# A change to a kernel

A Trainium2 kernel in Tile. Each change is traced through the code before it is run; then its result is given, and at the end why.

## The inputs

From the reference program:

~~~python
D_MODEL = 1024
BATCH = 1
SEQ = 1024
DEPTH = 2
N_MIXERS = 2
N_CONV_LAYERS = (DEPTH + 1) // 2
N_ATTN_LAYERS = DEPTH // 2
WIDTH = D_MODEL
N_PROJ = 4
CONV_K = 3
N_DIFF_HEADS = 8
HEAD_DIM = 64
V_DIM = 2 * HEAD_DIM
N_MAPS = 2 * N_DIFF_HEADS
NUM_BUCKETS = 32
MAX_EXACT = NUM_BUCKETS // 2
REL_MAX_DIST = 128
Q_BLOCK = 128
RMS_EPS = 1e-6
kernel_name = "hybrid_shortconv_diffattn_trunk"
_drawn_inputs = setup_inputs
def setup_inputs(seed: int = 0) -> dict:
    key = jax.random.key(seed)
    ks = jax.random.split(key, 13)
    f32 = jnp.float32
    x = jax.random.normal(ks[0], (BATCH, SEQ, D_MODEL), f32)
    norm_g = 1.0 + 0.02 * jax.random.normal(ks[1], (DEPTH, D_MODEL), f32)
    w_in = jax.random.normal(ks[2], (DEPTH, D_MODEL, N_PROJ * WIDTH), f32) * D_MODEL ** -0.5
    w_out = jax.random.normal(ks[3], (DEPTH, WIDTH, D_MODEL), f32) * WIDTH ** -0.5
    conv_w = jax.random.normal(ks[4], (N_CONV_LAYERS, WIDTH, CONV_K), f32) * CONV_K ** -0.5
    lambda_q1 = 0.1 * jax.random.normal(ks[5], (N_ATTN_LAYERS, HEAD_DIM), f32)
    lambda_k1 = 0.1 * jax.random.normal(ks[6], (N_ATTN_LAYERS, HEAD_DIM), f32)
    lambda_q2 = 0.1 * jax.random.normal(ks[7], (N_ATTN_LAYERS, HEAD_DIM), f32)
    lambda_k2 = 0.1 * jax.random.normal(ks[8], (N_ATTN_LAYERS, HEAD_DIM), f32)
    subln_g = 1.0 + 0.02 * jax.random.normal(ks[9], (N_ATTN_LAYERS, V_DIM), f32)
    rel_bias = 0.5 * jax.random.normal(ks[10], (NUM_BUCKETS, N_MAPS), f32)
    final_g = 1.0 + 0.02 * jax.random.normal(ks[11], (D_MODEL,), f32)
    return {"x": x, "norm_g": norm_g, "w_in": w_in, "w_out": w_out, "conv_w": conv_w,
            "lambda_q1": lambda_q1, "lambda_k1": lambda_k1, "lambda_q2": lambda_q2,
            "lambda_k2": lambda_k2, "subln_g": subln_g, "rel_bias": rel_bias,
            "final_g": final_g}
def setup_inputs(seed=0):
    import zlib
    import numpy as np
    out = dict(_drawn_inputs(seed))
    spreads = {}
    factors = {'lambda_q1': 64.0,
     'lambda_q2': 3.051,
     'lambda_k2': 4.731,
     'subln_g': 21.768,
     'final_g': 8.003}
    for name, (base, spread) in spreads.items():
        noise = np.random.default_rng([zlib.crc32(name.encode()), seed]).standard_normal(out[name].shape)
        drawn = base * np.exp(spread * noise) if base else spread * noise
        out[name] = __import__('jax').numpy.asarray(drawn.astype(out[name].dtype))
    for name, factor in factors.items():
        out[name] = (out[name] * factor).astype(out[name].dtype)
    return out
~~~

## The kernel

This version passes the check below.

~~~python
import math
from contextlib import ExitStack
import numpy as np
import concourse.bass as bass
import concourse.tile as tile
from concourse import mybir
from concourse._compat import with_exitstack
from concourse.masks import make_identity
F32 = mybir.dt.float32
F32R = mybir.dt.float32r
F16 = mybir.dt.float16
BF16 = mybir.dt.bfloat16
I32 = mybir.dt.int32
AF = mybir.ActivationFunctionType
ALU = mybir.AluOpType
AX = mybir.AxisListType.X
PSUM = bass.MemoryType.PSUM
DRAM = bass.MemoryType.DRAM
P = 128
D = 1024
S = 1024
KC = D // P
NH = 8
HD = 64
NMAPS = 16
NBUCK = 32
EPS = 1e-6
LAM_INIT = 0.8 - 0.6 * math.exp(-0.3)
MASK = -3.0e38
STRIP = 384
class Ring:
    def __init__(self, pool, tags):
        self.pool, self.tags, self.n = pool, tags, 0
    def tile(self, shape, dtype, name):
        tag = self.tags[self.n % len(self.tags)]
        self.n += 1
        return self.pool.tile(shape, dtype, tag=tag, name=name)
@with_exitstack
def trunk(ctx: ExitStack, tc: tile.TileContext, a: dict, out: bass.AP):
    nc = tc.nc
    V, A, G, T = nc.vector, nc.scalar, nc.gpsimd, nc.tensor
    dma = nc.sync.dma_start
    def f(t):
        return t.bitcast(F32)
    const = ctx.enter_context(tc.tile_pool(name="const", bufs=1))
    xp = ctx.enter_context(tc.tile_pool(name="xp", bufs=KC))
    wp = ctx.enter_context(tc.tile_pool(name="wp", bufs=1))
    sl = ctx.enter_context(tc.tile_pool(name="sl", bufs=1))
    sm = ctx.enter_context(tc.tile_pool(name="sm", bufs=1))
    dram = ctx.enter_context(tc.tile_pool(name="dram", bufs=1, space=DRAM))
    psm = ctx.enter_context(tc.tile_pool(name="psm", bufs=3, space=PSUM))
    pss = ctx.enter_context(tc.tile_pool(name="pss", bufs=2, space=PSUM))
    psa = ctx.enter_context(tc.tile_pool(name="psa", bufs=1, space=PSUM))
    WARM = 10
    def ring(name, n):
        return Ring(sl, [f"{name}{i}" for i in range(n)])
    r_k, r_q, r_v, r_z = ring("k", 4), ring("q", 5), ring("v", 4), ring("z", 2)
    r_p1, r_p2, r_w = ring("pa", 5), ring("pb", 3), ring("w", 1)
    y_tags = r_k.tags + r_q.tags + r_v.tags + r_p2.tags
    free = r_z.tags + r_p1.tags + r_w.tags
    g_sb = const.tile([P, 2, KC], F32, name="g_sb")
    dma(out=g_sb, in_=a["norm_g"])
    ident = const.tile([P, P], F32, name="ident")
    ones_r = const.tile([P, P], F32R, name="ones_r")
    ones = f(ones_r)
    ones16 = const.tile([P, 1], BF16, name="ones16")
    neghalf = const.tile([P, KC], F32, name="neghalf")
    cw = const.tile([P, KC, 3], F32, name="cw")
    fg = const.tile([P, KC], F32, name="fg")
    gsub = const.tile([P, 1], F32, name="gsub")
    rcol = const.tile([P, KC], F32, name="rcol")
    r_bc = const.tile([P, S], F32, name="r_bc")
    def constants():
        make_identity(nc, ident)
        V.memset(neghalf, 1.0)
        V.tensor_copy(out=ones_r, in_=neghalf[:, 0:1].to_broadcast([P, P]))
        V.memset(ones16, 1.0)
        V.memset(neghalf, -0.5)
        dma(out=cw, in_=a["conv_w"])
        V.tensor_scalar(out=cw, in0=cw, scalar1=0.5, scalar2=None, op0=ALU.mult)
        dma(out=fg, in_=a["final_g"])
        dma(out=gsub, in_=a["subln_g"])
        V.tensor_scalar(out=gsub, in0=gsub, scalar1=0.5 * (1.0 - LAM_INIT), scalar2=None, op0=ALU.mult)
    zero = sl.tile([P, 512], F16, tag=free[0], name="zero")
    V.memset(zero, 0.0)
    warm = psa.tile([P, 512], F32, tag="av", name="warm")
    for i in range(WARM):
        T.matmul(warm, lhsT=zero[:, :P], rhs=zero, start=True, stop=True)
    def unit(src, dst=None, raw=None, gain=None):
        wr = wp.tile([P, D], F32, tag="wr", bufs=1, name="wr") if raw is None else raw
        dma(out=wr, in_=src)
        wh, wl = dst or [wp.tile([P, D], F32R, tag=t, bufs=2, name=t) for t in ("wh", "wl")]
        with tc.high_priority():
            if gain is None:
                A.activation(out=wh, in_=wr, func=AF.Copy)
                G.tensor_tensor(out=wl, in0=wr, in1=f(wh), op=ALU.subtract)
            else:
                A.activation(out=wh, in_=wr, func=AF.Copy, scale=gain)
                V.scalar_tensor_tensor(out=wl, in0=wr, scalar=gain, in1=f(wh), op0=ALU.mult, op1=ALU.subtract)
        return wh, wl
    def mm3(ps, wh, wl, rh, rl, ranges, ks=range(KC)):
        for k in ks:
            s = slice(k * P, (k + 1) * P)
            for w, r in ((wh, rh), (wh, rl), (wl, rh)):
                for o, t, n in ranges:
                    T.matmul(ps[:, o:o + n], lhsT=w[:, s], rhs=r[k][:, t:t + n],
                             start=(k == 0 and r is rh and w is wh), stop=(k == KC - 1 and w is wl))
    HALF = (slice(0, 512), slice(512, 1024))
    FULL = ((0, 0, 512), (512, 512, 512))
    def new_x():
        xh = [xp.tile([P, S], F32R, tag="xh", name=f"xh{k}") for k in range(KC)]
        xl = [xp.tile([P, S], F32R, tag="xl", name=f"xl{k}") for k in range(KC)]
        return xh, xl
    def bf16_parts(sq, r1, r2, engs):
        def upper(t):
            return t.bitcast(BF16).rearrange("p (n two) -> p n two", two=2)[:, :, 1]
        engs[0].tensor_tensor(out=r1, in0=sq, in1=upper(sq), op=ALU.subtract)
        engs[1].tensor_tensor(out=r2, in0=r1, in1=upper(r1), op=ALU.subtract)
        return upper(sq), upper(r1), r2
    def col_sums(parts, n):
        cps = psa.tile([P, 512], F32, tag="av", name="cps")
        one = ones[:, 0:1] if parts[0].dtype == F32 else ones16
        for b in range(n):
            for i, part in enumerate(parts):
                T.matmul(cps[:, b:b + 1], lhsT=part[:, b * P:(b + 1) * P], rhs=one,
                         start=(i == 0), stop=(i == len(parts) - 1))
        return cps[:, :n]
    def norm_cols(sqs, n, rdst, tmp=None):
        if tmp:
            for sq in sqs[1:]:
                V.tensor_tensor(out=sqs[0], in0=sqs[0], in1=sq, op=ALU.add)
            sqs = bf16_parts(sqs[0], *tmp, (V, V))
        cps = col_sums(sqs, n)
        ms = const.tile([P, KC], F32, tag="ms", bufs=1, name="ms")
        V.tensor_scalar(out=ms[:, :n], in0=cps, scalar1=1.0 / D, scalar2=EPS, op0=ALU.mult, op1=ALU.add)
        G.tensor_tensor(out=rdst, in0=ms[:, :n], in1=neghalf[:, :n], op=ALU.pow)
    def spread(r, tiles, eng):
        n = r.shape[-1]
        rh = const.tile([P, 2, 4], F32R, tag="rh", bufs=2, name="rh")
        rh, rl = rh[:, 0, :n], rh[:, 1, :n]
        eng.tensor_copy(out=rh, in_=r)
        eng.tensor_tensor(out=rl, in0=r, in1=f(rh), op=ALU.subtract)
        for src, dg in zip((rh, rl), tiles):
            eng.tensor_tensor(out=dg, in0=ident.unsqueeze(1).to_broadcast([P, n, P]),
                              in1=f(src).unsqueeze(2).to_broadcast([P, n, P]), op=ALU.mult)
    def rows(tiles, n, at=None):
        pool, tag = at or (psa, "av")
        bps = pool.tile([P, 512], F32, tag=tag, name="bps")
        for i, dg in enumerate(tiles):
            T.matmul(bps[:, :n * P], lhsT=ones_r, rhs=dg.rearrange("p a b -> p (a b)"), start=(i == 0), stop=(i == 1))
        return bps[:, :n * P]
    def norm_rows(rsrc, dst, n, tags):
        for b0 in range(0, n, 4):
            nb = min(4, n - b0)
            dgs = sl.tile([P, 2, nb, P], F32R, tag=tags[b0 // 4 % len(tags)], name="dg")
            dgs = dgs[:, 0], dgs[:, 1]
            spread(rsrc[:, b0:b0 + nb], dgs, V)
            bps = rows(dgs, nb, (psm, "mm") if b0 else None)
            if dst is not None:
                A.activation(out=dst[:, b0 * P:(b0 + nb) * P], in_=bps, func=AF.Copy)
        return bps
    x2d = dram.tile([KC, P, S], F32, name="x2d")
    rrd = dram.tile([NH, 2, 512], F32, name="rrd")
    yd = dram.tile([NH, 2, P, 512], F32, name="yd")
    stripd = dram.tile([NMAPS, STRIP], F32, name="stripd")
    t_r2, t_acc, t_sq, t_v, t_xr, t_t = free[0], free[1], free[2], free[3], free[4:6], free[6:8]
    r_xr, r_t = Ring(sl, t_xr), Ring(sl, t_t)
    xh, xl = new_x()
    w3 = [(sl.tile([P, D], F32R, tag=y_tags[7 + 3 * u], name="w3h"),
           sl.tile([P, D], F32R, tag=y_tags[8 + 3 * u], name="w3l"),
           sl.tile([P, D], F32, tag=y_tags[9 + 3 * u], name="w3r")) for u in range(3)]
    ps3 = [[(pss.tile([P, 1024], F32, tag="sc", name="big"), FULL)],
           [(pss.tile([P, 1024], F32, tag="sc", name="big"), FULL)],
           [(psm.tile([P, 512], F32, tag="mm", name="mm"), ((0, 0, 512),)),
            (psm.tile([P, 512], F32, tag="mm", name="mm"), ((0, 512, 512),))]]
    acc = sl.tile([P, S], F32, tag=t_acc, name="acc")
    xrs = {}
    def pieces(k):
        return HALF if k == 0 else (slice(0, S),)
    def load_x(k):
        xrs[k] = r_xr.tile([P, S], F32, name="xr")
        for s in pieces(k):
            dma(out=xrs[k][:, s], in_=a["xT"][k][:, s])
    def split_x(k):
        xr = xrs.pop(k)
        for s in pieces(k):
            V.tensor_scalar(out=xh[k][:, s], in0=xr[:, s], scalar1=g_sb[:, 0, k:k + 1], scalar2=None, op0=ALU.mult)
            V.scalar_tensor_tensor(out=xl[k][:, s], in0=xr[:, s], scalar=g_sb[:, 0, k:k + 1], in1=f(xh[k])[:, s],
                                   op0=ALU.mult, op1=ALU.subtract)
        if k == 0:
            A.activation(out=acc, in_=xr, func=AF.Square)
            return
        sq = sl.tile([P, S], F32, tag=t_sq, name="sq")
        A.activation(out=sq, in_=xr, func=AF.Square)
        G.tensor_tensor(out=acc, in0=acc, in1=sq, op=ALU.add)
    for k2 in range(0, KC, 2):
        s2 = slice(k2 * P, (k2 + 2) * P)
        for u, (wh, wl, wr) in enumerate(w3):
            dma(out=wr[:, s2], in_=a["w_in0"][u][:, s2])
            if u == 0:
                load_x(k2)
        load_x(k2 + 1)
        for u, (wh, wl, wr) in enumerate(w3):
            A.activation(out=wh[:, s2], in_=wr[:, s2], func=AF.Copy)
            G.tensor_tensor(out=wl[:, s2], in0=wr[:, s2], in1=f(wh)[:, s2], op=ALU.subtract)
        for k in (k2, k2 + 1):
            split_x(k)
            for (wh, wl, _), pts in zip(w3, ps3):
                for pt, rng in pts:
                    mm3(pt, wh, wl, xh, xl, rng, ks=(k,))
        if k2 == 0:
            constants()
    with tc.high_priority(offset=100):
        norm_cols([acc], KC, rcol, (r_xr.tile([P, S], F32, name="r1"), r_xr.tile([P, S], BF16, name="r2")))
        norm_rows(rcol, r_bc, KC, [t_acc, t_xr[0]])
    r2 = sl.tile([P, S], F32, tag=t_r2, name="r2")
    V.tensor_tensor(out=r2, in0=r_bc, in1=r_bc, op=ALU.mult)
    yh = [sl.tile([P, S], F32R, tag=y_tags[2 * k], name=f"yh{k}") for k in range(KC)]
    yl = [sl.tile([P, S], F32R, tag=y_tags[2 * k + 1], name=f"yl{k}") for k in range(KC)]
    for c in range(KC):
        ps = {}
        for gi, gname in enumerate("cuzb"):
            if c == 0 and gi < 3:
                ps[gname] = [pt[:, o:o + 512] for pt, rng in ps3[gi] for o, _, _ in rng]
            else:
                wh, wl = unit(a["w_in0"][4 * c + gi])
                pt = pss.tile([P, 1024], F32, tag="sc", name="big")
                mm3(pt, wh, wl, xh, xl, FULL)
                ps[gname] = [pt[:, s] for s in HALF]
            if gname == "c":
                crs = []
                for i, s in enumerate(HALF):
                    cr = sm.tile([P, 512], F32, tag="hi", bufs=2, name="cr")
                    if c == 0:
                        A.activation(out=cr, in_=ps["c"][i], func=AF.Copy)
                    else:
                        V.tensor_tensor(out=cr, in0=ps["c"][i], in1=r2[:, s], op=ALU.mult)
                    crs.append(cr)
            elif gname == "u":
                v = sl.tile([P, S], F32, tag=t_v, name="v")
                for i, s in enumerate(HALF):
                    V.tensor_tensor(out=v[:, s], in0=ps["u"][i], in1=crs[i], op=ALU.mult)
                if c == 0:
                    V.tensor_tensor(out=v, in0=v, in1=r2, op=ALU.mult)
                t = r_t.tile([P, S], F32, name="t")
                G.tensor_scalar(out=t, in0=v, scalar1=cw[:, c, 2:3], scalar2=0.0, op0=ALU.mult, op1=ALU.add)
                for j in (1, 2):
                    V.scalar_tensor_tensor(out=t[:, j:], in0=v[:, :S - j], scalar=cw[:, c, 2 - j:3 - j],
                                           in1=t[:, j:], op0=ALU.mult, op1=ALU.add)
            elif gname == "z":
                zs = []
                for i, s in enumerate(HALF):
                    zr = sm.tile([P, 512], F32, tag="lo", bufs=2, name="zr")
                    V.tensor_tensor(out=zr, in0=ps["z"][i], in1=r_bc[:, s], op=ALU.mult)
                    th = sm.tile([P, 512], F32, tag=("dgh", "dgl")[i], name="th")
                    A.activation(out=th, in_=zr, func=AF.Tanh, scale=0.5)
                    V.scalar_tensor_tensor(out=th, in0=th, scalar=1.0, in1=zr, op0=ALU.add, op1=ALU.mult)
                    G.tensor_tensor(out=th, in0=th, in1=r_bc[:, s], op=ALU.mult)
                    zs.append(th)
                for i, s in enumerate(HALF):
                    G.tensor_tensor(out=t[:, s], in0=t[:, s], in1=zs[i], op=ALU.mult)
            else:
                for i, s in enumerate(HALF):
                    V.tensor_tensor(out=t[:, s], in0=ps["b"][i], in1=t[:, s], op=ALU.mult)
                A.activation(out=yh[c], in_=t, func=AF.Copy)
                V.tensor_tensor(out=yl[c], in0=t, in1=f(yh[c]), op=ALU.subtract)
    rb = sl.tile([NBUCK, NMAPS], F32, tag=t_r2, name="rb")
    dma(out=rb, in_=a["rel_bias"])
    oh = sl.tile([NBUCK, 256], F32, tag=t_sq, name="oh")
    dma(out=oh, in_=a["onehot"])
    bias_ps = psa.tile([P, 512], F32, tag="av", name="bias_ps")
    T.matmul(bias_ps[:NMAPS, :256], lhsT=rb, rhs=oh, start=True, stop=True)
    strip = sl.tile([NMAPS, STRIP], F32, tag=t_v, name="strip")
    V.memset(strip[:, :P - 1], MASK)
    V.tensor_copy(out=strip[:, P - 1:P + 255], in_=bias_ps[:NMAPS, :256])
    V.memset(strip[:, P + 255:], 0.0)
    dma(out=stripd, in_=strip)
    lq = sl.tile([P, 4, HD], F32, tag=t_r2, name="lq")
    dma(out=lq, in_=a["lam"].unsqueeze(0).partition_broadcast(P))
    lp = sl.tile([P, 2, HD], F32, tag=t_v, name="lp")
    V.tensor_tensor(out=lp, in0=lq[:, 0:4:2, :], in1=lq[:, 1:4:2, :], op=ALU.mult)
    ls = const.tile([P, 2], F32, name="ls")
    V.reduce_sum(out=ls, in_=lp, axis=AX)
    le = const.tile([P, 2], F32, name="le")
    A.activation(out=le, in_=ls, func=AF.Exp)
    lam = const.tile([P, 1], F32, name="lam")
    V.tensor_tensor(out=lam, in0=le[:, 0:1], in1=le[:, 1:2], op=ALU.subtract)
    V.tensor_scalar(out=lam, in0=lam, scalar1=LAM_INIT, scalar2=None, op0=ALU.add)
    lab = const.tile([P, 1], F32, name="lab")
    V.scalar_tensor_tensor(out=lab, in0=lam, scalar=-1.0, in1=lam, op0=ALU.mult, op1=ALU.max)
    V.tensor_scalar(out=lab, in0=lab, scalar1=1.0, scalar2=None, op0=ALU.add)
    V.reciprocal(out=lab, in_=lab)
    cc = const.tile([P, 1], F32, name="cc")
    V.tensor_scalar(out=cc, in0=lab, scalar1=2.0 ** 14, scalar2=None, op0=ALU.mult)
    nlam = const.tile([P, 1], F32, name="nlam")
    V.tensor_scalar(out=nlam, in0=lam, scalar1=-1.0, scalar2=None, op0=ALU.mult)
    ec2 = const.tile([P, 1], F32, name="ec2")
    V.tensor_scalar(out=ec2, in0=cc, scalar1=cc, scalar2=EPS, op0=ALU.mult, op1=ALU.mult)
    V.tensor_scalar(out=ec2, in0=ec2, scalar1=1e-37, scalar2=None, op0=ALU.max)
    xh, xl = new_x()
    acc = sl.tile([P, S], F32, tag=t_acc, name="acc")
    for d in range(KC):
        wh, wl = unit(a["w_out0"][d])
        xr = r_xr.tile([P, S], F32, name="xr")
        dma(out=xr, in_=a["xT"][d])
        pt = pss.tile([P, 1024], F32, tag="sc", name="big")
        mm3(pt, wh, wl, yh, yl, FULL)
        x2 = r_t.tile([P, S], F32, name="x2")
        V.tensor_tensor(out=x2, in0=pt, in1=xr, op=ALU.add)
        A.activation(out=xh[d], in_=x2, func=AF.Copy, scale=g_sb[:, 1, d:d + 1])
        V.scalar_tensor_tensor(out=xl[d], in0=x2, scalar=g_sb[:, 1, d:d + 1], in1=f(xh[d]),
                               op0=ALU.mult, op1=ALU.subtract)
        dma(out=x2d[d], in_=x2)
        if d == 0:
            A.activation(out=acc, in_=x2, func=AF.Square)
        else:
            sq = sl.tile([P, S], F32, tag=t_sq, name="sq")
            A.activation(out=sq, in_=x2, func=AF.Square)
            if d < KC - 1:
                G.tensor_tensor(out=acc, in0=acc, in1=sq, op=ALU.add)
    def input_norm():
        norm_cols([acc, sq], KC, rcol, (r_xr.tile([P, S], F32, name="r1"), r_xr.tile([P, S], BF16, name="r2")))
        norm_rows(rcol, r_bc, KC, [t_acc, t_xr[0]])
    heads = [dict() for _ in range(NH)]
    def proj(src, halves=(0, 1)):
        wh, wl = unit(src)
        for half in halves:
            s = HALF[half]
            pt = psm.tile([P, 512], F32, tag="mm", name="mm")
            mm3(pt, wh, wl, xh, xl, ((0, s.start, 512),))
            yield half, s, pt
    def proj_z(h, keep=None):
        for half, s, pt in proj(a["w_in1"][2 * NH + h]):
            with tc.high_priority():
                zr = sm.tile([P, 512], F32, tag="tq", name="zr")
                V.tensor_tensor(out=zr, in0=pt, in1=r_bc[:, s], op=ALU.mult)
            th = sm.tile([P, 512], F32, tag="hi", bufs=2, name="th") if keep is None else keep[:, s]
            A.activation(out=th, in_=zr, func=AF.Tanh, scale=0.5)
            V.scalar_tensor_tensor(out=th, in0=th, scalar=1.0, in1=zr, op0=ALU.add, op1=ALU.mult)
            if keep is None:
                o = heads[h]["o"]
                G.tensor_tensor(out=o[:, s], in0=o[:, s], in1=th, op=ALU.mult)
                dma(out=yd[h, half], in_=o[:, s])
    def proj_qk(h, kind, norm=None):
        own = (slice(0, HD), slice(HD, P))
        heads[h][kind] = tiles = {}
        if kind == "k":
            for m in range(2):
                tiles[m] = r_k.tile([P, S], F32R, name="kt")
        for half, s, pt in proj(a["w_in1"][(NH if kind == "k" else 0) + h], dict.fromkeys(g // 2 for g in order(h))):
            if norm and half == 0:
                norm()
            if kind == "q":
                for m in range(2):
                    tiles[m, half] = r_q.tile([P, 2, 512], F32R, name="qt")
            with tc.high_priority():
                tq = sm.tile([P, 512], F32, tag="tq", name="tq")
                if kind == "k":
                    V.scalar_tensor_tensor(out=tq, in0=pt, scalar=HD ** -0.5, in1=r_bc[:, s],
                                           op0=ALU.mult, op1=ALU.mult)
                    lo = sm.tile([P, 512], F32R, tag="lo", bufs=2, name="lo")
                    for m in range(2):
                        A.activation(out=tiles[m][own[m], s], in_=tq[own[m]], func=AF.Copy)
                        (G, V)[m].tensor_tensor(out=lo[own[m]], in0=tq[own[m]], in1=f(tiles[m])[own[m], s], op=ALU.subtract)
                        dma(out=f(tiles[m])[own[1 - m], s], in_=f(lo)[own[m]])
                else:
                    V.tensor_tensor(out=tq, in0=pt, in1=r_bc[:, s], op=ALU.mult)
                    for m in range(2):
                        qt = tiles[m, half]
                        A.activation(out=qt[own[m], 0, :], in_=tq[own[m]], func=AF.Copy)
                        G.tensor_tensor(out=qt[own[m], 1, :], in0=tq[own[m]], in1=f(qt)[own[m], 0, :], op=ALU.subtract)
                        dma(out=f(qt)[own[1 - m], ::-1, :], in_=f(qt)[own[m]])
    def proj_v(j, halves=range(4)):
        ws = [unit(a["w_v"][j, i]) for i in range(2)]
        if 0 in halves:
            vh, vl = (r_v.tile([P, KC, 256], F16, name="vt") for part in range(2))
            aux = r_w.tile([P, 4, 256], F32, name="aux")
            sq = sm.tile([P, 256], F32R, tag="sqw", name="sq")
            for k in range(KC):
                A.activation(out=aux[:, k % 4, :], in_=f(ws[k // 4][0])[:, (k % 4) * 256:(k % 4 + 1) * 256],
                             func=AF.Square, scale=g_sb[:, 1, k:k + 1])
                if k:
                    V.tensor_tensor(out=sq if k == KC - 1 else aux[:, k % 4, :], in0=aux[:, (k - 1) % 4, :],
                                    in1=aux[:, k % 4, :], op=ALU.add)
            nps = psa.tile([P, 512], F32, tag="av", name="nps")
            T.matmul(nps[:, :256], lhsT=ones_r, rhs=sq, start=True, stop=True)
            srow = aux[:, 0, :]
            half = aux[:, 1, :].bitcast(I32)
            V.tensor_scalar(out=half, in0=nps[:, :256].bitcast(I32), scalar1=24, scalar2=None, op0=ALU.logical_shift_right)
            V.tensor_scalar(out=half, in0=half, scalar1=-1, scalar2=199, op0=ALU.mult, op1=ALU.add)
            V.tensor_scalar(out=srow.bitcast(I32), in0=half, scalar1=23, scalar2=None, op0=ALU.logical_shift_left)
            sd = aux[:, 2, :].rearrange("p (a b) -> p a b", b=P)
            G.tensor_tensor(out=sd, in0=srow.rearrange("p (a b) -> p a b", b=P),
                            in1=ident.unsqueeze(1).to_broadcast([P, 2, P]), op=ALU.mult)
            us = sm.tile([P, 2], F32, tag="us", bufs=2, name="us")
            V.reduce_sum(out=us, in_=sd, axis=AX)
            V.reciprocal(out=us, in_=us)
            for h in (2 * j, 2 * j + 1):
                heads[h]["v"] = vh, vl, us[:, h % 2:h % 2 + 1], srow
        vh, vl, _, srow = heads[2 * j]["v"]
        for tp in halves:
            pt = psm.tile([P, 2, 256], F32, tag="mm", name="mm")
            for i in range(2):
                ts = slice((2 * tp + i) * P, (2 * tp + i + 1) * P)
                for k in range(KC):
                    wh, wl = ws[k // 4]
                    kk = slice((k % 4) * 256, (k % 4 + 1) * 256)
                    T.matmul(pt[:, i, :], lhsT=xh[k][:, ts], rhs=wh[:, kk], start=(k == 0), stop=False)
                    T.matmul(pt[:, i, :], lhsT=xh[k][:, ts], rhs=wl[:, kk], start=False, stop=False)
                    T.matmul(pt[:, i, :], lhsT=xl[k][:, ts], rhs=wh[:, kk], start=False, stop=(k == KC - 1))
            bs = slice(2 * tp, 2 * tp + 2)
            with tc.high_priority():
                tv = sm.tile([P, 2, 256], F32, tag="tq", name="tv")
                for i in range(2):
                    V.scalar_tensor_tensor(out=tv[:, i, :], in0=pt[:, i, :], scalar=rcol[:, 2 * tp + i:2 * tp + i + 1],
                                           in1=srow, op0=ALU.mult, op1=ALU.mult)
                A.activation(out=vh[:, bs, :], in_=tv, func=AF.Copy)
                G.tensor_tensor(out=vl[:, bs, :], in0=tv, in1=vh[:, bs, :], op=ALU.subtract)
    def scores(h, g, qi):
        hd = heads[h]
        qb = 2 * g + qi
        L = (qb + 1) * P
        n = max(256, L)
        st = sm.tile([P, 2], F32, tag="st", bufs=4, name="st")
        p1_ = r_p1.tile([P, S], F32, name="p1")
        p2_ = r_p2.tile([P, S], F32, name="p2")
        near = slice(max(0, L - 256), L)
        nw = min(256, L)
        off = 128 if qb == 4 else 0
        for maps in ((0, 1),) if n <= 512 else ((0,), (1,)):
            sc = pss.tile([P, len(maps), 1024 // len(maps)], F32, tag="sc", name="sc")[:, :, off:]
            for i, m in enumerate(maps):
                qt = hd["q"][m, g // 2]
                kt = hd["k"][m]
                ts = slice((qb % 4) * P, (qb % 4 + 1) * P)
                cuts = sorted({0, min(n, 512 - off), n})
                for c0, c1_ in zip(cuts, cuts[1:]):
                    for var in range(2):
                        T.matmul(sc[:, i, c0:c1_], lhsT=qt[:, var, ts], rhs=kt[:, c0:c1_],
                                 start=(var == 0), stop=(var == 1))
            ms = slice(maps[0], maps[-1] + 1)
            V.tensor_tensor(out=sc[:, :, near], in0=sc[:, :, near], in1=hd["bias"][:, ms, nw - 1::-1], op=ALU.add)
            nm = sm.tile([P, 2], F32, tag="nm", bufs=4, name="nm")
            V.tensor_reduce(out=nm[:, ms], in_=sc[:, :, :L], axis=AX, op=ALU.max, negate=True)
            for i, m in enumerate(maps):
                A.activation(out=(p1_, p2_)[m][:, :L], in_=sc[:, i, :L], func=AF.Exp, bias=nm[:, m:m + 1],
                             accum_out=st[:, m:m + 1])
        cs = sm.tile([P, 2], F32, tag="cs", bufs=2, name="cs")
        V.reciprocal(out=cs, in_=st)
        V.tensor_scalar(out=cs[:, 1:2], in0=cs[:, 1:2], scalar1=st[:, 0:1], scalar2=nlam, op0=ALU.mult, op1=ALU.mult)
        V.tensor_scalar(out=cs[:, 0:1], in0=cs[:, 0:1], scalar1=cc, scalar2=None, op0=ALU.mult)
        V.scalar_tensor_tensor(out=p1_[:, :L], in0=p2_[:, :L], scalar=cs[:, 1:2], in1=p1_[:, :L],
                               op0=ALU.mult, op1=ALU.add)
        p16 = p2_.bitcast(F16)
        ah, al = p16[:, :L], p16[:, L:2 * L]
        if qb >= 5:
            A.activation(out=p1_[:, :L], in_=p1_[:, :L], func=AF.Copy, scale=cs[:, 0:1])
            A.activation(out=ah, in_=p1_[:, :L], func=AF.Copy)
            G.tensor_tensor(out=al, in0=p1_[:, :L], in1=ah, op=ALU.subtract)
        else:
            A.activation(out=ah, in_=p1_[:, :L], func=AF.Copy, scale=cs[:, 0:1])
            V.scalar_tensor_tensor(out=al, in0=p1_[:, :L], scalar=cs[:, 0:1], in1=ah, op0=ALU.mult, op1=ALU.subtract)
        at = p1_.bitcast(F16).rearrange("p (b q) -> p b q", q=P)
        dma(out=at[:, :2 * qb + 2, :], in_=p16[:, :2 * L], transpose=True)
        hd["at", qb] = at
    def values(h, g):
        hd = heads[h]
        es = slice((h % 2) * P, (h % 2 + 1) * P)
        vh, vl, us, _ = hd["v"]
        av = psa.tile([P, 512], F32, tag="av", name="av")
        for qi in range(2):
            qb = 2 * g + qi
            at = hd["at", qb]
            for kb in range(qb + 1):
                for v, r in ((vh, kb), (vh, qb + 1 + kb), (vl, kb)):
                    T.matmul(av[:, qi * P:(qi + 1) * P], lhsT=v[:, kb, es], rhs=at[:, r, :],
                             start=(kb == 0 and r == 0 and v is vh), stop=(kb == qb and v is vl))
        if "o" not in hd:
            hd["o"] = r_z.tile([P, S], F32, name="o")
        with tc.high_priority():
            V.tensor_scalar(out=hd["o"][:, g * 256:(g + 1) * 256], in0=av[:, :256], scalar1=us, scalar2=None, op0=ALU.mult)
    def head_norm(h, half):
        o = heads[h]["o"][:, HALF[half]]
        sq = sm.tile([P, 512], F32, tag="dgh", name="sqo")
        A.activation(out=sq, in_=o, func=AF.Square)
        parts = bf16_parts(sq, sm.tile([P, 512], F32, tag="dgl", name="r1"),
                           sm.tile([P, 512], BF16, tag="r2", name="r2"), (G, G))
        cps = col_sums(parts, 4)
        rr = sm.tile([P, 4], F32, tag="rr", bufs=2, name="rr")
        V.tensor_scalar(out=rr, in0=cps, scalar1=1.0 / P, scalar2=ec2, op0=ALU.mult, op1=ALU.add)
        G.tensor_tensor(out=rr, in0=rr, in1=neghalf[:, 0:4], op=ALU.pow)
        with nc.allow_non_contiguous_dma(reason="512 single elements"):
            dma(out=rrd[h, half].rearrange("(b p) -> p b", p=P), in_=rr)
        rb = sm.tile([P, 512], F32, tag="dgh", name="rb")
        dma(out=rb, in_=rrd[h, half].unsqueeze(0).partition_broadcast(P))
        yield
        G.tensor_tensor(out=o, in0=o, in1=rb, op=ALU.mult)
        yield
    norms = []
    def attention(h):
        heads[h]["bias"] = bias = sm.tile([P, 2, 256], F32, tag="bias", bufs=2, name="bias")
        src = stripd[2 * h:2 * h + 1, :]
        dma(out=bias, in_=bass.AP(src.tensor, src.offset, [[1, P], [STRIP, 2], [1, 256]]))
        for i, g in enumerate(order(h)):
            for qi in range(2):
                scores(h, g, qi)
            values(h, g)
            if i % 2 == 0 and norms:
                next(norms.pop())
            if i % 2:
                norms.append(head_norm(h, g // 2))
                next(norms[-1])
    AHEAD = 4000
    def order(h):
        return (3, 2, 1, 0) if h in DESC else (0, 1, 2, 3)
    DESC = (1, 3)
    proj_qk(0, "k", input_norm)
    proj_qk(0, "q")
    proj_v(0)
    for h in range(NH):
        with tc.high_priority(offset=AHEAD):
            attention(h)
        if h + 1 < NH:
            proj_qk(h + 1, "k")
            proj_qk(h + 1, "q")
        if h > 0:
            proj_z(h - 1)
        if h + 2 - h % 2 < NH:
            proj_v(h // 2 + 1, (2 * (h % 2), 2 * (h % 2) + 1))
    L7 = NH - 1
    next(norms.pop())
    sz7 = r_k.tile([P, S], F32, name="sz7")
    proj_z(L7, sz7)
    o7 = heads[L7]["o"]
    yh, yl = new_x()
    r_yr = Ring(sl, [r_k.tags[1], r_q.tags[r_q.n % 5]])
    def split_y(h, half, yr):
        s = HALF[half]
        A.activation(out=yh[h][:, s], in_=yr, func=AF.Copy)
        (G, V)[h % 2].tensor_tensor(out=yl[h][:, s], in0=yr, in1=f(yh[h])[:, s], op=ALU.subtract)
    def fetch_y(half, r_yr):
        s = HALF[half]
        for h in range(L7):
            if h % 2 == 0:
                yr2 = r_yr.tile([P, 2, 512], F32, name="yr")
            dma(out=yr2[:, h % 2, :], in_=yd[h, half])
            split_y(h, half, yr2[:, h % 2, :])
        V.tensor_tensor(out=o7[:, s], in0=o7[:, s], in1=sz7[:, s], op=ALU.mult)
        split_y(L7, half, o7[:, s])
    def out_part(t0, n, x3s):
        ts = slice(t0, t0 + n)
        acc = sm.tile([P, n], F32, tag="tq", name="acc") if n == 512 else sm.tile([P, n], F32, tag="bias", bufs=2, name="acc")
        for d in range(KC):
            wh, wl = out_unit(d)
            xr = sm.tile([P, n], F32, tag="hi", bufs=2, name="xr")
            dma(out=xr, in_=x2d[d][:, ts])
            pt = psm.tile([P, 512], F32, tag="mm", name="mm")
            mm3(pt, wh, wl, yh, yl, ((0, t0, n),))
            x3 = x3s[d // 2][:, d % 2, :]
            with tc.high_priority():
                V.tensor_tensor(out=x3, in0=pt[:, :n], in1=xr, op=ALU.add)
            if d == 0:
                A.activation(out=acc, in_=x3, func=AF.Square)
            else:
                sq = sm.tile([P, n], F32, tag="dgh", name="sq")
                A.activation(out=sq, in_=x3, func=AF.Square)
                if d < KC - 1:
                    G.tensor_tensor(out=acc, in0=acc, in1=sq, op=ALU.add)
            A.activation(out=x3, in_=x3, func=AF.Copy, scale=fg[:, d:d + 1])
        return acc, sq
    def finish(t0, n, x3s, accs):
        nb = n // P
        rc = const.tile([P, 4], F32, tag="rc", bufs=2, name="rc")
        tmp = None if t0 + n == S else (sm.tile([P, n], F32, tag="dgl", name="r1"), sm.tile([P, n], BF16, tag="r2", name="r2"))
        norm_cols(accs, nb, rc[:, :nb], tmp)
        rt = None if t0 + n == S else r_bc[:, t0:t0 + n]
        rps = norm_rows(rc, rt, nb, r_p1.tags[:1])
        for d in range(0, KC, 2):
            pair = x3s[d // 2]
            eng, r = (V, rps[:, :n]) if rt is None else (G, rt)
            eng.tensor_tensor(out=pair, in0=pair, in1=r.unsqueeze(1).to_broadcast([P, 2, n]), op=ALU.mult)
            dma(out=out[d:d + 2, :, t0:t0 + n].rearrange("d p t -> p d t"), in_=pair)
    def x3_tiles(tags, n):
        tiles = [sl.tile([P, 1024 // n, n], F32, tag=tag, name="x3") for tag in tags]
        return [t[:, i:i + 2, :] for t in tiles for i in range(0, 1024 // n, 2)]
    fetch_y(0, r_yr)
    q7 = [r_q.tags[(r_q.n + 1 + i) % 5] for i in range(4)]
    wtags = [None] * 4 + r_v.tags[:2] + q7 + r_k.tags[2:] + r_w.tags + r_p2.tags
    wo = []
    def out_unit(d):
        if d == len(wo):
            dst = None if d < 2 else [sl.tile([P, D], F32R, tag=t, name="wo") for t in wtags[2 * d:2 * d + 2]]
            raw = r_yr.tile([P, D], F32, name="wr") if d % 2 else None
            wo.append(unit(a["w_out1"][d], dst, raw, gsub))
        return wo[d]
    x3a = x3_tiles(r_v.tags[2:] + r_z.tags[:1] + r_p1.tags[1:2], 512)
    accs = out_part(0, 512, x3a)
    fetch_y(1, r_yr)
    finish(0, 512, x3a, accs)
    for t0, tags in ((512, r_p1.tags[2:4]), (768, [r_p1.tags[4]] + r_z.tags[1:])):
        x3b = x3_tiles(tags, 256)
        finish(t0, 256, x3b, out_part(t0, 256, x3b))
def _onehot():
    d = np.arange(256)
    large = 16 + (np.log(np.maximum(d, 1).astype(np.float32) / np.float32(16))
                  / np.float32(math.log(8.0)) * np.float32(16)).astype(np.int32)
    b = np.where(d < 16, d, np.minimum(large, NBUCK - 1))
    m = np.zeros((NBUCK, 256), np.float32)
    m[b, np.arange(256)] += 1.0
    m[NBUCK - 1] -= 1.0
    return m
def _layout(i):
    c = np.ascontiguousarray
    w_in, w_out = np.asarray(i["w_in"]), np.asarray(i["w_out"])
    w0 = w_in[0].reshape(KC, P, 4, KC, P)[:, :, [1, 2, 3, 0]]
    w1 = w_in[1].reshape(KC, P, 4, KC, P)
    ar = {
        "xT": c(np.asarray(i["x"])[0].T).reshape(KC, P, S),
        "w_in0": c(w0.transpose(3, 2, 1, 0, 4)).reshape(32, P, D),
        "w_in1": c(w1[:, :, [0, 1, 3]].transpose(2, 3, 1, 0, 4)).reshape(24, P, D),
        "w_v": c(w_in[1][:, 2 * D:3 * D].reshape(2, 4, P, 4, 256).transpose(3, 0, 2, 1, 4)).reshape(4, 2, P, D),
        "w_out0": c(w_out[0].reshape(KC, P, KC, P).transpose(2, 1, 0, 3)).reshape(KC, P, D),
        "w_out1": c(w_out[1].reshape(KC, P, KC, P).transpose(2, 1, 0, 3)).reshape(KC, P, D),
        "norm_g": c(np.asarray(i["norm_g"]).reshape(2, KC, P).transpose(2, 0, 1)),
        "final_g": c(np.asarray(i["final_g"]).reshape(KC, P).T),
        "conv_w": c(np.asarray(i["conv_w"])[0].reshape(KC, P, 3).transpose(1, 0, 2)),
        "subln_g": c(np.asarray(i["subln_g"])[0].reshape(P, 1)),
        "rel_bias": c(np.asarray(i["rel_bias"])),
        "lam": c(np.stack([np.asarray(i[n])[0] for n in ("lambda_q1", "lambda_k1", "lambda_q2", "lambda_k2")])),
        "onehot": _onehot(),
    }
    return ar
def kernel(**inputs):
    import concourse.bacc as bacc
    from concourse.bass_utils import run_bass_kernel_spmd as run
    nc = bacc.Bacc("TRN2", target_bir_lowering=False, num_devices=1)
    arrays, aps = {}, {}
    for name, arr in _layout(inputs).items():
        arrays[f"in_{name}"] = arr
        aps[name] = nc.dram_tensor(f"in_{name}", arr.shape, mybir.dt.from_np(arr.dtype), kind="ExternalInput").ap()
    out = nc.dram_tensor("out_T", (KC, P, S), F32, kind="ExternalOutput").ap()
    with tile.TileContext(nc, schedule_with_timeline_sim=True) as tc:
        trunk(tc, aps, out)
    r = run(nc, [arrays], core_ids=[0])
    got = np.asarray(r.results[0]["out_T"]).reshape(D, S)
    return np.ascontiguousarray(got.T).reshape(1, S, D)
~~~

## The check

Each version is built for the chip and then run in the instruction-level simulator with its race detector on. The run must end, and the outputs must be finite and agree with the reference within bounds. A version can fail by a data race, a semaphore race, a deadlock, NaN or inf, wrong values, a read of memory that it has not written, or a refusal by the build. The simulator fills memory that was never written with NaN and refuses most reads of bytes that still belong to an earlier tile. Tile gives a tile its slot at its first write; tiles of one tag take their slots in the order in which the code first writes them, while other ready work may be reordered; a deadlock over slots is found when the kernel is built. The race detector takes semaphore waits and drains, with what follows from them, as order. Queue order serves between TensorE's matmuls and transposes, except in the row-tile case below; on another engine it does not order a compute instruction's write after an earlier compute instruction's read, whatever the distance. It also counts as data races, when nothing orders them, two engines on one PSUM bank and 32-partition quadrant, reads included; two matmuls from different row tiles of one tiling mode into one bank and quadrant; and two Pool instructions in which different Q7 cores both read or both write the same 16 partitions, the cores being counted from each operand's start partition. A wait on an engine's compute instruction covers its earlier compute instructions. Most reads of SBUF or PSUM bytes last written under another tensor's name are refused, padding included.

## Change 1, to the kernel above

~~~diff
--- before.py
+++ after.py
@@ -341,15 +341,16 @@
                 o = heads[h]["o"]
                 G.tensor_tensor(out=o[:, s], in0=o[:, s], in1=th, op=ALU.mult)
                 dma(out=yd[h, half], in_=o[:, s])
-    def proj_qk(h, kind, norm=None):
+            yield
+    def proj_qk(h, kind, norm=False):
         own = (slice(0, HD), slice(HD, P))
         heads[h][kind] = tiles = {}
         if kind == "k":
             for m in range(2):
                 tiles[m] = r_k.tile([P, S], F32R, name="kt")
-        for half, s, pt in proj(a["w_in1"][(NH if kind == "k" else 0) + h], dict.fromkeys(g // 2 for g in order(h))):
+        for half, s, pt in proj(a["w_in1"][(NH if kind == "k" else 0) + h], (0, 1)):
             if norm and half == 0:
-                norm()
+                yield
             if kind == "q":
                 for m in range(2):
                     tiles[m, half] = r_q.tile([P, 2, 512], F32R, name="qt")
@@ -370,6 +371,7 @@
                         A.activation(out=qt[own[m], 0, :], in_=tq[own[m]], func=AF.Copy)
                         G.tensor_tensor(out=qt[own[m], 1, :], in0=tq[own[m]], in1=f(qt)[own[m], 0, :], op=ALU.subtract)
                         dma(out=f(qt)[own[1 - m], ::-1, :], in_=f(qt)[own[m]])
+            yield
     def proj_v(j, halves=range(4)):
         ws = [unit(a["w_v"][j, i]) for i in range(2)]
         if 0 in halves:
@@ -398,16 +400,23 @@
             for h in (2 * j, 2 * j + 1):
                 heads[h]["v"] = vh, vl, us[:, h % 2:h % 2 + 1], srow
         vh, vl, _, srow = heads[2 * j]["v"]
+        pts = {tp: psm.tile([P, 2, 256], F32, tag="mm", name="mm") for tp in halves}
+        for u, (wh, wl) in enumerate(ws):
+            for tp in halves:
+                for i in range(2):
+                    ts = slice((2 * tp + i) * P, (2 * tp + i + 1) * P)
+                    for k in range(4 * u, 4 * u + 4):
+                        kk = slice((k % 4) * 256, (k % 4 + 1) * 256)
+                        T.matmul(pts[tp][:, i, :], lhsT=xh[k][:, ts], rhs=wh[:, kk], start=(k == 0 and i == 0), stop=False,
+                                 skip_group_check=True)
+                        T.matmul(pts[tp][:, i, :], lhsT=xh[k][:, ts], rhs=wl[:, kk], start=False, stop=False,
+                                 skip_group_check=True)
+                        T.matmul(pts[tp][:, i, :], lhsT=xl[k][:, ts], rhs=wh[:, kk], start=False, stop=(k == KC - 1),
+                                 skip_group_check=True)
+            if u == 0:
+                yield
         for tp in halves:
-            pt = psm.tile([P, 2, 256], F32, tag="mm", name="mm")
-            for i in range(2):
-                ts = slice((2 * tp + i) * P, (2 * tp + i + 1) * P)
-                for k in range(KC):
-                    wh, wl = ws[k // 4]
-                    kk = slice((k % 4) * 256, (k % 4 + 1) * 256)
-                    T.matmul(pt[:, i, :], lhsT=xh[k][:, ts], rhs=wh[:, kk], start=(k == 0), stop=False)
-                    T.matmul(pt[:, i, :], lhsT=xh[k][:, ts], rhs=wl[:, kk], start=False, stop=False)
-                    T.matmul(pt[:, i, :], lhsT=xl[k][:, ts], rhs=wh[:, kk], start=False, stop=(k == KC - 1))
+            pt = pts[tp]
             bs = slice(2 * tp, 2 * tp + 2)
             with tc.high_priority():
                 tv = sm.tile([P, 2, 256], F32, tag="tq", name="tv")
@@ -416,6 +425,7 @@
                                            in1=srow, op0=ALU.mult, op1=ALU.mult)
                 A.activation(out=vh[:, bs, :], in_=tv, func=AF.Copy)
                 G.tensor_tensor(out=vl[:, bs, :], in0=tv, in1=vh[:, bs, :], op=ALU.subtract)
+        yield
     def scores(h, g, qi):
         hd = heads[h]
         qb = 2 * g + qi
@@ -485,6 +495,7 @@
         A.activation(out=sq, in_=o, func=AF.Square)
         parts = bf16_parts(sq, sm.tile([P, 512], F32, tag="dgl", name="r1"),
                            sm.tile([P, 512], BF16, tag="r2", name="r2"), (G, G))
+        yield
         cps = col_sums(parts, 4)
         rr = sm.tile([P, 4], F32, tag="rr", bufs=2, name="rr")
         V.tensor_scalar(out=rr, in0=cps, scalar1=1.0 / P, scalar2=ec2, op0=ALU.mult, op1=ALU.add)
@@ -493,47 +504,50 @@
             dma(out=rrd[h, half].rearrange("(b p) -> p b", p=P), in_=rr)
         rb = sm.tile([P, 512], F32, tag="dgh", name="rb")
         dma(out=rb, in_=rrd[h, half].unsqueeze(0).partition_broadcast(P))
-        yield
         G.tensor_tensor(out=o, in0=o, in1=rb, op=ALU.mult)
         yield
-    norms = []
-    def attention(h):
+    def bias_of(h):
         heads[h]["bias"] = bias = sm.tile([P, 2, 256], F32, tag="bias", bufs=2, name="bias")
         src = stripd[2 * h:2 * h + 1, :]
         dma(out=bias, in_=bass.AP(src.tensor, src.offset, [[1, P], [STRIP, 2], [1, 256]]))
-        for i, g in enumerate(order(h)):
-            for qi in range(2):
-                scores(h, g, qi)
-            values(h, g)
-            if i % 2 == 0 and norms:
-                next(norms.pop())
-            if i % 2:
-                norms.append(head_norm(h, g // 2))
-                next(norms[-1])
-    AHEAD = 4000
-    def order(h):
-        return (3, 2, 1, 0) if h in DESC else (0, 1, 2, 3)
-    DESC = (1, 3)
-    proj_qk(0, "k", input_norm)
-    proj_qk(0, "q")
-    proj_v(0)
+    L7 = NH - 1
+    blocks = [(h, qb) for h in range(NH) for qb in range(8)]
+    LAG = 3
+    kq = {(h, kind): proj_qk(h, kind, norm=h == 0) for h in range(NH) for kind in "kq"}
+    zg = {h: proj_z(h) for h in range(L7)}
+    def gate7():
+        sz7.append(r_k.tile([P, S], F32, name="sz7"))
+        yield from proj_z(L7, sz7[0])
+    sz7 = []
+    zg[L7] = gate7()
+    def k(h):
+        next(kq[h, "k"])
+    def q(h):
+        next(kq[h, "q"])
+    def z(h):
+        next(zg[h])
+    vs = {}
+    def v(j, part):
+        if (j, part) not in vs:
+            vs[j, part] = proj_v(j, (2 * part, 2 * part + 1))
+        next(vs[j, part])
+    fill = {i: [] for i in range(8 * NH)}
     for h in range(NH):
-        with tc.high_priority(offset=AHEAD):
-            attention(h)
-        if h + 1 < NH:
-            proj_qk(h + 1, "k")
-            proj_qk(h + 1, "q")
-        if h > 0:
-            proj_z(h - 1)
-        if h + 2 - h % 2 < NH:
-            proj_v(h // 2 + 1, (2 * (h % 2), 2 * (h % 2) + 1))
-    L7 = NH - 1
-    next(norms.pop())
-    sz7 = r_k.tile([P, S], F32, name="sz7")
-    proj_z(L7, sz7)
-    o7 = heads[L7]["o"]
-    yh, yl = new_x()
-    r_yr = Ring(sl, [r_k.tags[1], r_q.tags[r_q.n % 5]])
+        items = []
+        if h < L7 - 1:
+            items += [(v, h // 2 + 1, h % 2)] * 2
+        if h < L7:
+            items += [(k, h + 1)] * 2
+        if h:
+            items += [(z, h - 1)] * 2
+        if h < L7:
+            items += [(q, h + 1)] * 2
+        else:
+            items = [None, (z, h), (z, h), None, (z, h - 1), (z, h - 1)]
+        items = [None] * (h == L7 - 1) + items
+        for i, item in enumerate(items, 8 * h):
+            fill[i].append(item)
+    yh, yl, wo = [], [], []
     def split_y(h, half, yr):
         s = HALF[half]
         A.activation(out=yh[h][:, s], in_=yr, func=AF.Copy)
@@ -545,13 +559,14 @@
                 yr2 = r_yr.tile([P, 2, 512], F32, name="yr")
             dma(out=yr2[:, h % 2, :], in_=yd[h, half])
             split_y(h, half, yr2[:, h % 2, :])
-        V.tensor_tensor(out=o7[:, s], in0=o7[:, s], in1=sz7[:, s], op=ALU.mult)
+        o7 = heads[L7]["o"]
+        V.tensor_tensor(out=o7[:, s], in0=o7[:, s], in1=sz7[0][:, s], op=ALU.mult)
         split_y(L7, half, o7[:, s])
-    def out_part(t0, n, x3s):
+    def out_part(t0, n, x3s, wtags=None, r_yr=None):
         ts = slice(t0, t0 + n)
         acc = sm.tile([P, n], F32, tag="tq", name="acc") if n == 512 else sm.tile([P, n], F32, tag="bias", bufs=2, name="acc")
         for d in range(KC):
-            wh, wl = out_unit(d)
+            wh, wl = out_unit(d, wtags, r_yr)
             xr = sm.tile([P, n], F32, tag="hi", bufs=2, name="xr")
             dma(out=xr, in_=x2d[d][:, ts])
             pt = psm.tile([P, 512], F32, tag="mm", name="mm")
@@ -559,6 +574,7 @@
             x3 = x3s[d // 2][:, d % 2, :]
             with tc.high_priority():
                 V.tensor_tensor(out=x3, in0=pt[:, :n], in1=xr, op=ALU.add)
+            sq = None
             if d == 0:
                 A.activation(out=acc, in_=x3, func=AF.Square)
             else:
@@ -567,7 +583,7 @@
                 if d < KC - 1:
                     G.tensor_tensor(out=acc, in0=acc, in1=sq, op=ALU.add)
             A.activation(out=x3, in_=x3, func=AF.Copy, scale=fg[:, d:d + 1])
-        return acc, sq
+            yield acc, sq
     def finish(t0, n, x3s, accs):
         nb = n // P
         rc = const.tile([P, 4], F32, tag="rc", bufs=2, name="rc")
@@ -583,23 +599,66 @@
     def x3_tiles(tags, n):
         tiles = [sl.tile([P, 1024 // n, n], F32, tag=tag, name="x3") for tag in tags]
         return [t[:, i:i + 2, :] for t in tiles for i in range(0, 1024 // n, 2)]
-    fetch_y(0, r_yr)
-    q7 = [r_q.tags[(r_q.n + 1 + i) % 5] for i in range(4)]
-    wtags = [None] * 4 + r_v.tags[:2] + q7 + r_k.tags[2:] + r_w.tags + r_p2.tags
-    wo = []
-    def out_unit(d):
+    def out_unit(d, wtags, r_yr):
         if d == len(wo):
             dst = None if d < 2 else [sl.tile([P, D], F32R, tag=t, name="wo") for t in wtags[2 * d:2 * d + 2]]
             raw = r_yr.tile([P, D], F32, name="wr") if d % 2 else None
             wo.append(unit(a["w_out1"][d], dst, raw, gsub))
         return wo[d]
-    x3a = x3_tiles(r_v.tags[2:] + r_z.tags[:1] + r_p1.tags[1:2], 512)
-    accs = out_part(0, 512, x3a)
-    fetch_y(1, r_yr)
-    finish(0, 512, x3a, accs)
-    for t0, tags in ((512, r_p1.tags[2:4]), (768, [r_p1.tags[4]] + r_z.tags[1:])):
-        x3b = x3_tiles(tags, 256)
-        finish(t0, 256, x3b, out_part(t0, 256, x3b))
+    def layer1():
+        ahead = kq[0, "k"], kq[0, "q"]
+        for it in ahead:
+            next(it)
+        input_norm()
+        for it in ahead:
+            next(it)
+        for it in ahead:
+            next(it)
+        for part in (0, 0, 1, 1):
+            v(0, part)
+        norms = []
+        for i, (h, qb) in enumerate(blocks):
+            if "bias" not in heads[h]:
+                bias_of(h)
+            scores(h, qb // 2, qb % 2)
+            for it in norms:
+                next(it)
+            norms = []
+            for item in fill[i]:
+                if item:
+                    item[0](*item[1:])
+            if i >= LAG and (i - LAG) % 2:
+                ph, pqb = blocks[i - LAG]
+                values(ph, pqb // 2)
+                if pqb % 4 == 3:
+                    norms.append(head_norm(ph, pqb // 4))
+                    next(norms[-1])
+        r_yr = Ring(sl, [r_k.tags[1], r_q.tags[r_q.n % 5]])
+        q7 = [r_q.tags[(r_q.n + 1 + i) % 5] for i in range(4)]
+        wtags = [None] * 4 + r_v.tags[:2] + q7 + r_k.tags[2:] + r_z.tags[:1] + r_p2.tags
+        yh[:], yl[:] = new_x()
+        fetch_y(0, r_yr)
+        x3a = x3_tiles(r_p1.tags[4:] + r_w.tags + r_v.tags[2:], 512)
+        for d, accs in enumerate(out_part(0, 512, x3a, wtags, r_yr)):
+            for it in norms:
+                next(it)
+            norms = []
+            if d in (0, 3):
+                values(L7, 2 + d // 3)
+            if d == 3:
+                norms.append(head_norm(L7, 1))
+                next(norms[0])
+        fetch_y(1, r_yr)
+        done = [(0, 512, x3a, accs)]
+        for t0, tags in ((512, r_p1.tags[2:4]), (768, r_p1.tags[1:2] + r_z.tags[1:])):
+            x3b = x3_tiles(tags, 256)
+            for d, accs in enumerate(out_part(t0, 256, x3b)):
+                if d == 2:
+                    finish(*done.pop())
+            done.append((t0, 256, x3b, accs))
+        finish(*done.pop())
+    with tc.manual_schedule(engines={mybir.EngineType.PE}):
+        layer1()
 def _onehot():
     d = np.arange(256)
     large = 16 + (np.log(np.maximum(d, 1).astype(np.float32) / np.float32(16))
~~~

### Trace

**1. Hunks in order.**
- `proj_z` and `proj_qk` become generators, one yield per half. The h=0 pair also stops before evacuation (tiles mm, tq, kt, qt).
- `proj_v` keeps two mm banks open over both weight units, with one `start` per bank.
- `head_norm` moves its first yield before `col_sums` (dgh, dgl, r2, av).
- `attention` becomes a block list with LAG 3 and a `fill` table.
- `out_part` becomes a generator. `finish` runs at d=2 of the next part. `wtags` and the `x3` tags are changed.
- PE is placed under `manual_schedule`, in code order.

**2. Do the `next` counts match the yields?**
- k and q have two yields, three for h=0. Head 0 gets three `next` calls each, around `input_norm()`; the others get two.
- v has two yields, after u==0 and at the end. `[(v, ...)] * 2` gives two.
- z(0..5) come from lists h=1..6. z(6) and z(7) come from list 7. Each is called twice.
- `head_norm` has two yields: one `next` on creation, one in the next trip.
- No StopIteration and no missing half.

**3. New names.** `yh, yl = [], []` is rebound after the layer-0 matmuls were traced, then filled by `yh[:], yl[:] = new_x()`. `sz7[0]` is filled by `gate7` at i=57. `input_norm` still reads the layer-0 `acc` and `sq`. The functions k, q, v, z shadow only names no longer read at that level.

**4. Start-up banks.** k0 and q0 hold two of three mm slots, unevacuated because r_bc is missing. `norm_rows` takes av for b0=0 and mm for b0=4, which is the third. The A copy frees it, r_bc is complete, and the two evacuations proceed. Both wp pairs stay with k and q until their second halves. This closes with no slot to spare.

**5. PSUM groups in `proj_v`.** `pts[tp]` is [P,2,256] fp32, 2048 bytes, one bank. Its first matmul (i=0, k=0) has start and clears the bank's bits. The first of i=1 has `start=False`, finds clear bits and overwrites. In u=1 both column ranges have set bits and add. The Trainium skill's PSUM page gives this as a valid idiom: `first_mm` only on the first matmul, groups on disjoint columns. Per element the terms keep their k order. No other `start` hits that bank between the two parts.

**6. p1 ring, 5 tags.** Values run at even i over blocks i-4 and i-3. At i=4 blocks 0..4 are live, five tiles. Block 5 reuses block 0's tag after `values(0,0)`, which precedes it in PE order. Middle: i=20 holds 16..20. End: i=62 consumes 58 and 59, leaving 60..63 in tags pa0..pa3 and pa4 free.

**7. q ring, 5 tags.** Head h+1 takes indices 4h+4..4h+7.
- For h=1..5 the second half is filled at 8h+7, after `scores(h,7)`.
- For head 0 it comes at i=5: index 7 takes tag 2, still read by scores at i=6 and 7.
- Can PE block on that? The q matmuls write mm. V moves them to tq, which frees the bank. Only the A, G and DMA writes into qt wait. Scores 6 and 7 need neither tq nor another mm bank; the next tq user is at i=9. PE goes on and the slot is released. Head 6 (fill at i=54, last read at i=55) is alike. No cycle.

**8. v and us against the lag.** v(2,0) is filled at i=16 and 17, yet its vh tag and its `us` slot (bufs=2) belong to j=0 until `values(1,3)` at i=18. The first `tv` holds tq, so `pts[1]` holds one mm bank. Before those values PE must issue scores(18) and k(3) half 0, which need one mm bank (two are free) and one wp pair (freed by u=0 at i=16). `nps` needs aux, whose previous srow was last read at i=9. PE reaches `values(1,3)` and the chain unwinds. v(3,0) at i=32,33 against i=34 has the same shape.

**9. k, o, z.** k(h+1) reuses head h-1's tags after its scores ended. o(h) is first written at 8h+4; o(h-2) was stored by z(h-2) at 8(h-1)+5 or earlier. z(h-1) starts no sooner than 8h+3, where the norm's second `next` precedes the fill in the same trip. So yd receives normalised data.

**10. Tail tags.** Head 7's v sits in v2,v3.
- `x3a` is pa4, w0, v2, v3. Writes to v2 start at d=4, after `values(L7,3)` at d=3 in PE order.
- r_q.n=32: r_yr is k1,q2 and q7 is q3,q4,q0,q1, all read by scores 63 or earlier.
- `wtags` has 4+2+4+2+1+3=16 entries. z0 was head 6's o, stored at i=60,61.
- `fetch_y(0)` reads o7 half 0, normalised at i=63. Half 1 is normalised at d=4, before `fetch_y(1)`.
- Later x3b tiles: pa2,pa3, then pa1,z1, with pa0 for dg. All are released by then.

**11. dgh with one slot.** sqo is written after d=3, then sq(d=4), then rb. sq(d=4) waits for the cps matmul, which follows d=4's matmuls on PE. PE needs only mm slots there, freed by the V write to x3. Deferred `finish`: the next part's sq at d=1 waits for the V add of the old acc and sq, which depends on nothing in the new part. Its cps matmul comes after d=2 on PE and waits on no later PE work. The yielded pair at d=7 has a real sq.

**12. Legality and Pool.** No tag grows: aux and x3 are both 4 KiB, and so are o and wo. PSUM stays at 3+4+1 banks. No new Pool operand is in PSUM. The half-partition G reads of tq are separated from full reads of the next tq tile by the slot release and its rewrite. `manual_schedule` and `skip_group_check` are builder arguments whose code is not printed.

**13. Weighing.** The riskiest places are slot waits that point forward in PE order: q(1) half 1 at i=5, v(2,0) at i=17, and dgh at d=4. Each closes as steps 7, 8 and 11 trace it: PE reaches the releasing instructions with the mm banks that are free or that V evacuates. The one-start bank is closed by `start=(k == 0 and i == 0)`. No fault follows; the forecast is a pass, with the residual risk a deadlock found by the build.

Verdict before the run: it passes the check (chance of passing: 80 in 100).

### Result

The version passed the check. It also gave the right result on a Trainium2 chip.

## Why change 1 passed

A near version deadlocked:

~~~text
DeadlockException: Deadlock detected!
Tile bias_4564 (needed by I-4565, InstDMACopy from kernel.py::504) is waiting for a slot of tag 'bias' (without tag= or offset=, a tile's tag is its name) of pool 'sm' (bufs=2); all of that tag's slots are held by bias_3282, bias_3848.
Tile wr_3361 (needed by I-3362, InstDMACopy from kernel.py::91) is waiting for a slot of tag 'wr' (without tag= or offset=, a tile's tag is its name) of pool 'wp' (bufs=1); all of that tag's slots are held by wr_3032.
[cut]
~~~

From that version to this one (the hunks that bear on the fault; 4 others are left out):

~~~diff
--- before.py
+++ after.py
@@ -520,20 +527,25 @@
     def z(h):
         next(zg[h])
+    vs = {}
     def v(j, part):
-        proj_v(j, (2 * part, 2 * part + 1))
+        if (j, part) not in vs:
+            vs[j, part] = proj_v(j, (2 * part, 2 * part + 1))
+        next(vs[j, part])
     fill = {i: [] for i in range(8 * NH)}
-    for h in range(L7 - 1):
-        n = 8 * h
-        fill[n].append((q, h))
-        fill[n + 1].append((v, h // 2 + 1, h % 2))
-        for i, item in ((3, (k, h + 1)), (4, (q, h + 1)), (5, (k, h + 1))):
-            fill[n + i].append(item)
+    for h in range(NH):
+        items = []
+        if h < L7 - 1:
+            items += [(v, h // 2 + 1, h % 2)] * 2
+        if h < L7:
+            items += [(k, h + 1)] * 2
         if h:
-            fill[n + 6].append((z, h - 1))
-            fill[n + 7].append((z, h - 1))
-    n = 8 * (L7 - 1)
-    for i, item in ((0, (k, L7)), (1, (q, L7)), (2, (z, L7 - 2)), (3, (k, L7)), (4, (q, L7 - 1)), (6, (z, L7 - 2)),
-                    (8, (q, L7)), (9, (z, L7 - 1)), (11, (z, L7)), (13, (z, L7 - 1)), (14, (z, L7))):
-        fill[n + i].append(item)
+            items += [(z, h - 1)] * 2
+        if h < L7:
+            items += [(q, h + 1)] * 2
+        else:
+            items = [None, (z, h), (z, h), None, (z, h - 1), (z, h - 1)]
+        items = [None] * (h == L7 - 1) + items
+        for i, item in enumerate(items, 8 * h):
+            fill[i].append(item)
     yh, yl, wo = [], [], []
     def split_y(h, half, yr):
@@ -601,6 +613,8 @@
         for it in ahead:
             next(it)
-        next(kq[0, "k"])
-        proj_v(0, range(4))
+        for it in ahead:
+            next(it)
+        for part in (0, 0, 1, 1):
+            v(0, part)
         norms = []
         for i, (h, qb) in enumerate(blocks):
~~~

The tightest place is the pair of weight slots. `wh` and `wl` have `bufs=2`, a suspended `proj_qk` keeps its pair until its second half, and `ws = [unit(a["w_v"][j, i]) for i in range(2)]` needs both pairs at once when 0 is in `halves`, since the `nps` matmul sums the squares of both units before the matmuls that read the first. PE runs in code order under `manual_schedule`, so a half placed later cannot free a pair early.

The passing version advances both members of `ahead` a third time before any `v(0, part)`, so both pairs are free. In the fill table, the two steps of each v, k, z and q follow one another with no other projection between them. No v meets an open pair.

The near version ran only `next(kq[0, "k"])` before `proj_v(0, range(4))`. The second half of q(0) stood in `fill[n].append((q, h))`, after v on PE. Its pair stayed held, so v's second unit could not write `wh`, and its raw tile kept the single `wr` slot.

The message fits: `wr_3361` waits behind `wr_3032`. Likely `wr_3032` is v(0)'s second unit and `wr_3361` the first of v(1), in block 1; `bias_4564` is then a later victim. The printed part of the message does not name the `wh` wait. The slot counts come from the code; the printed lines show two of the waits, and the cycle is read from the code.

The trace in hindsight. Step 4 came nearest: "Both wp pairs stay with k and q until their second halves". It stopped short of the point that the first `proj_v` needs both pairs and that the third `next` precedes it. Step 2's counts supply that fact. Step 13 ranked q(1) half 1, v(2,0) and dgh as riskiest and left out the weight pairs. The pass settles the forward slot waits of steps 7, 8 and 11 and the one-start bank of step 5 for this build, and the correct chip result supports that bank idiom. Step 12 rested on builder arguments, `manual_schedule` and `skip_group_check`, whose code is not printed.

To carry over. When projections become generators under a fixed PE order, count the weight pairs held by every suspended one at each point, and check that a routine needing two units at once starts only after the others' last halves.
